# A change to a kernel

A Trainium2 kernel in raw Bass. Each change is traced through the code before it is run; then its result is given, and at the end why.

## The inputs

From the reference program:

~~~python
D_MODEL = 2048
BATCH = 1
SEQ = 256
DEPTH = 1
CHUNK = 64
Q_BLOCK = 128
N_MIXERS = 3
RMS_EPS = 1e-6
SB_HEADS = 16
SB_HEAD_DIM = D_MODEL // SB_HEADS
HG_HEADS = 16
HG_KEY_DIM = D_MODEL // HG_HEADS
HG_VAL_DIM = D_MODEL // HG_HEADS
HG_WIDTH = HG_HEADS * HG_KEY_DIM
MLA_HEADS = 16
MLA_NOPE = 128
MLA_ROPE = 64
MLA_V = 128
MLA_Q_RANK = 768
MLA_KV_RANK = 512
ROPE_THETA = 10000.0
D_FF = 4 * D_MODEL
MIX_WIDTH = D_MODEL
POOL_WIDTH = MIX_WIDTH // 2
POOL_WINDOWS = (2, 4, 8, 16)
POOL_GROUPS = len(POOL_WINDOWS)
POOL_GROUP_DIM = POOL_WIDTH // POOL_GROUPS
NSA_HEADS = 16
NSA_HEAD_DIM = (MIX_WIDTH - POOL_WIDTH) // NSA_HEADS
NSA_KV_GROUPS = 4
NSA_Q_PER_KV = NSA_HEADS // NSA_KV_GROUPS
KV_WIDTH = NSA_KV_GROUPS * NSA_HEAD_DIM
N_BRANCH = 3
CMP_BLOCK = 32
CMP_STRIDE = 16
CMP_HIDDEN = 256
SEL_BLOCK = 64
N_SEL = 8
WINDOW = 512
FORCE_SCORE = 1e4
IN_SPLITS = (POOL_WIDTH, NSA_HEADS * NSA_HEAD_DIM) + (KV_WIDTH,) * 6 + (NSA_HEADS * N_BRANCH,)
REL_BUCKETS = 32
def setup_inputs(seed=0):
    out = dict(first_inputs(seed))
    for name, value in second_inputs(seed + 1).items():
        if name != "x":
            out[name + "_2"] = value
    return out
def setup_inputs(seed=0):
    import zlib
    import numpy as np
    out = dict(_drawn_inputs(seed))
    spreads = {}
    factors = {'mix_norm_w_2': 2.977,
     'q_norm_w_2': 8.0,
     'k_norm_w_2': 8.0,
     'cmp_k_pos_2': 5.661,
     'cmp_k_b1_2': 35.467,
     'cmp_v_b1_2': 64.0,
     'pool_scale_2': 8.637,
     'ffn_norm_w_2': 16.879,
     'ple_norm_w_2': 64.0,
     'rel_bias_2': 2.975,
     'cmp_v_pos_2': 8.0}
    for name, (base, spread) in spreads.items():
        noise = np.random.default_rng([zlib.crc32(name.encode()), seed]).standard_normal(out[name].shape)
        drawn = base * np.exp(spread * noise) if base else spread * noise
        out[name] = __import__('jax').numpy.asarray(drawn.astype(out[name].dtype))
    for name, factor in factors.items():
        out[name] = (out[name] * factor).astype(out[name].dtype)
    return out
~~~

## The kernel

This version passes the check below. Parts that the changes do not touch are left out, as marked.

~~~python
from contextlib import ExitStack
import numpy as np
import concourse.bass as bass
from concourse import mybir
P = 128
F32 = mybir.dt.float32
U32 = mybir.dt.uint32
ALU = mybir.AluOpType
ACT = mybir.ActivationFunctionType
AX_X = mybir.AxisListType.X
S = 256
D = 2048
# ... lines 13 to 22 left out
G, R, DK = 4, 4, 64
# ... lines 24 to 28 left out
PH, NK, TOPK = 8, 128, 16
SLOTS = PH * TOPK
EG = 2
GROUPS = 4
# ... lines 33 to 55 left out
def host_constants():
# ... lines 57 to 62 left out
    neg = np.concatenate([strict, np.zeros((P, P), np.float32), strict], axis=1)
    iota = np.broadcast_to(np.arange(TOPK, dtype=np.float32), (P, TOPK))
    cst = np.concatenate([ident, tri, ones, flip, neg, iota], axis=1)
# ... lines 66 to 71 left out
    band = np.concatenate([band[:P], band[P:, :, P:]], axis=2)
# ... lines 73 to 84 left out
def build(nc, a, out, line_dram):
    with ExitStack() as ctx:
# ... lines 87 to 129 left out
        idx = gbc[:, 0:MT * SLOTS].bitcast(U32)
        gts = gbc[:, MT * SLOTS:2 * MT * SLOTS]
        idxc = place("idxc", GROUPS * EG, U32)[0]
        hcur = place("hcur", GROUPS * EG)[0]
        hgel = place("hgel", GROUPS * EG)[0]
        wcur = place("wcur", GROUPS * EG)[0]
# ... lines 136 to 205 left out
        ubuf = [[big[:, s * 2048:(s + 1) * 2048] for s in pair] for pair in ((0, 1), (2, 6), (3, 4), (5, 7))]
        vbuf = [[vrows[:, (g * 2 + b) * 2048:(g * 2 + b + 1) * 2048] for b in range(EG)] for g in range(GROUPS)]
        xn = tm
        diag = [[eacc[:, (g * EG + b) * P:(g * EG + b + 1) * P] for b in range(EG)] for g in range(GROUPS)]
# ... lines 210 to 276 left out
        diag_ready = [sem(f"diag_ready{g}") for g in range(GROUPS)]
        idx_copied = sem("idx_copied")
        u_landed = [sem(f"u_landed{g}") for g in range(GROUPS)]
        v_landed = [sem(f"v_landed{g}") for g in range(GROUPS)]
        dots_done = [sem(f"dots_done{g}") for g in range(GROUPS)]
        gelu_done = [sem(f"gelu_done{g}") for g in range(GROUPS)]
        v_done = [sem(f"v_done{g}") for g in range(GROUPS)]
# ... lines 284 to 298 left out
        def _(sp):
# ... lines 300 to 303 left out
            def job(j, w, n0, k0=0, width=512, d=0):
                rows = w.rearrange("(c p) n -> p c n", p=P)
                for q in range(4):
                    unit(j, q, v3(raw, q * 2048, 4, 512)[:, :, 0:width],
                         rows[:, k0 + 4 * q:k0 + 4 * q + 4, bass.ds(n0, width)], d=d)
# ... lines 309 to 322 left out
            for n in range(8):
# ... lines 324 to 327 left out
                if n == 2:
# ... lines 329 to 331 left out
                    for n4 in range(2):
                        sp.dma_start(Xp[n4], bass.AP(line_dram.tensor, n4 * 4 * 512, [[1, P], [512, 4], [1, TRI_W]])
                                     ).then_inc(xp_landed[n4], 16)
                if n == 4:
                    for n4 in range(2, 4):
                        wait_aux_evac(sp, X["flip"] + 3 * (n4 - 2) + 2)
                        sp.dma_start(Xp[n4 - 2], bass.AP(line_dram.tensor, n4 * 4 * 512, [[1, P], [512, 4], [1, TRI_W]])
# ... lines 339 to 362 left out
            for q in range(4):
                if q % 2 == 0:
                    sp.wait_ge(v_done[q // 2], MT * SLOTS // (GROUPS * EG) * EG + EG)
                unit(J_GATE, q, v3(raw, q * 2048, 4, 512), rows[:, 4 * q:4 * q + 4, 0:512])
            for g in range(2, GROUPS):
                sp.wait_ge(v_done[g], MT * SLOTS // (GROUPS * EG) * EG + EG)
# ... lines 369 to 378 left out
        def _(act):
# ... lines 380 to 647 left out
            def gelus(m, i, g):
                act.wait_ge(dots_done[g], EG * (m * per + 1) + i * EG)
                nc.scalar.activation(hgel[:, g * EG:(g + 1) * EG], hcur[:, g * EG:(g + 1) * EG], ACT.Gelu,
                                     scale=rstd[:, m:m + 1]).then_inc(gelu_done[g], 1)
            per = SLOTS // (GROUPS * EG)
            best_weights(0)
            for m in range(MT):
                if m == 0:
                    for i in range(per // 2):
                        for g in range(GROUPS):
                            gelus(0, i, g)
                            step = GROUPS * i + g
                            if step in (10, 18, 26):
                                best_weights((step - 2) // 8)
                with act.Fori((1 - m) * per // 2, per) as i:
                    for g in range(GROUPS):
# ... lines 664 to 682 left out
        def _(dve):
# ... lines 684 to 1110 left out
            def expert_numbers(m, hh):
                at_ = m * SLOTS + hh * SH
                V_.scalar_tensor_tensor(idx[:, at_:at_ + SH], i1, float(NK), i2, ALU.mult, ALU.add).then_inc(idx_ready, 1)
# ... lines 1114 to 1116 left out
            def expert_weights(m, hh):
# ... lines 1118 to 1120 left out
                at_ = m * SLOTS + hh * SH
# ... lines 1122 to 1184 left out
            per = SLOTS // (GROUPS * EG)
            def dots(m, i, g):
                dve.wait_ge(u_landed[g], 16 * EG * (m * per + 1) + i * (16 * EG))
                for b in range(EG):
                    V_.tensor_tensor_reduce(out=ubuf[g][b], in0=ubuf[g][b], in1=xn[:, m, :], scale=1.0,
                                            scalar=0.0, op0=ALU.mult, op1=ALU.add,
                                            accum_out=hcur[:, g * EG + b:g * EG + b + 1]).then_inc(dots_done[g], 1)
            def weights(m, i, g):
                dve.wait_ge(gelu_done[g], m * per + 1 + i)
                V_.tensor_tensor(wcur[:, g * EG:(g + 1) * EG], hgel[:, g * EG:(g + 1) * EG],
                                 gts[:, bass.ds(i * (GROUPS * EG) + (m * SLOTS + g * EG), EG)], ALU.mult
                                 ).then_inc(w_done, 1)
                dve.wait_ge(w_done, GROUPS * m * per + g + 1 + i * GROUPS)
                dve.wait_ge(v_done[g], EG * m * per + EG + i * EG)
                for b in range(EG):
                    V_.tensor_scalar(diag[g][b], ident, wcur[:, g * EG + b:g * EG + b + 1], None, ALU.mult
                                     ).then_inc(diag_ready[g], 1)
            for m in range(MT):
                if m == 0:
                    for i in range(per // 2):
                        for g in range(GROUPS):
# ... lines 1206 to 1208 left out
                            step = GROUPS * i + g
# ... lines 1210 to 1215 left out
                        weights(0, i, GROUPS - 1)
                with dve.Fori((1 - m) * per // 2, per) as i:
                    dots(m, i, 0)
                    for g in range(1, GROUPS):
                        dots(m, i, g)
                        weights(m, i, g - 1)
                    weights(m, i, GROUPS - 1)
                dve.wait_ge(v_done[GROUPS - 1], EG * (m + 1) * per + EG)
# ... lines 1224 to 1247 left out
        def _(pe):
# ... lines 1249 to 1634 left out
            def sum_rows(m, i, last=False):
                for g in range(GROUPS):
                    pe.wait_ge(v_landed[g], 16 * EG * (m * per + 1) + i * (16 * EG))
                    for b in range(EG):
                        pe.wait_ge(diag_ready[g], EG * m * per + b + 1 + i * EG)
                        for n in range(NT):
                            mm = nc.tensor.matmul(banks[4 * m + n][:, :], diag[g][b], vbuf[g][b][:, n * 512:n * 512 + 512],
                                                  start=False, stop=last and g == GROUPS - 1 and b == EG - 1)
                        mm.then_inc(v_done[g], 1)
            per = SLOTS // (GROUPS * EG)
            wait_aux_evac(pe, X["psc"] + 7)
            wait_acc_evac(pe, A_WQ + 2)
            wait_acc_evac(pe, A_WQ + 3)
            for m in range(MT):
                for n in range(NT):
                    nc.tensor.matmul(banks[4 * m + n][:, :], ident, xr[:, m, n * 512:n * 512 + 512], start=True, stop=False)
                with pe.Fori(0, per - 1) as i:
                    sum_rows(m, i)
                sum_rows(m, per - 1, last=True)
            pe.wait_ge(peer_added, 2)
            pe.wait_ge(ple_landed, 32)
            wait_aux_free(pe, X["pt"])
            turn(X["pt"], [((2 * c + m) * P, pin[:, m, c * P:(c + 1) * P]) for c in range(2) for m in range(MT)])
            turn_stream(X["norm4"], 0)
            for n in range(NT):
                rows_job(J_GATE + n, A_GATE + n)
                for m in range(MT):
                    k = X["pp"] + 2 * n + m
                    wait_aux_free(pe, k)
                    for c in range(2):
                        mm = nc.tensor.matmul(aux(k)[:, :], pT[:, c, m * P:(m + 1) * P], plew[:, c, n * 512:n * 512 + 512],
                                              start=c == 0, stop=c == 1)
                    mm.then_inc(aux_done, 1)
        @block.gpsimd
        def _(pool):
            nc.gpsimd.memset(idxc[:, :], 0).then_inc(split_done, 8)
            pool.wait_ge(qk_norm, 2)
            nc.gpsimd.memset(flat[:, :, :, NCMP:], 0.0).then_inc(pads_ready, 1)
            wait_aux_evac(pool, X["qt"] + 3)
            nc.gpsimd.memset(big[:, 3584:3840], 0.0).then_inc(pads_ready, 1)
            pool.wait_ge(parts_used, used(J_WQ + 3))
            per = SLOTS // (GROUPS * EG)
            for g in range(GROUPS):
                pool.sem_inc(v_done[g], EG)
            def take_experts(m, i, g):
                nc.gpsimd.tensor_copy(idxc[:, g * EG:(g + 1) * EG],
                                      idx[:, bass.ds(i * (GROUPS * EG) + (m * SLOTS + g * EG), EG)]
                                      ).then_inc(idx_copied, 1)
                pool.wait_ge(idx_copied, 1)
                pool.sem_clear(idx_copied)
            def rows_u(g):
                for b in range(EG):
                    nc.gpsimd.indirect_dma_start(
                        out=ubuf[g][b], out_offset=None, in_=a["peer_u"],
                        in_offset=bass.IndirectOffsetOnAxis(ap=idxc[:, g * EG + b:g * EG + b + 1], axis=0),
                    ).then_inc(u_landed[g], 16)
            def rows_v(g):
                for b in range(EG):
                    nc.gpsimd.indirect_dma_start(
                        out=vbuf[g][b], out_offset=None, in_=a["peer_v"],
                        in_offset=bass.IndirectOffsetOnAxis(ap=idxc[:, g * EG + b:g * EG + b + 1], axis=0),
                    ).then_inc(v_landed[g], 16)
            pool.wait_ge(idx_ready, 1)
            pool.wait_ge(scm_moved, 3)
            wait_aux_evac(pool, X["psc"] + 6)
            wait_aux_evac(pool, X["psc"] + 7)
            for g in range(GROUPS):
                take_experts(0, 0, g)
                rows_u(g)
                rows_v(g)
            def more_rows(m, i):
                for g in range(GROUPS):
                    pool.wait_ge(v_done[g], EG * m * per + EG + i * EG)
                    take_experts(m, i, g)
                    rows_u(g)
                    rows_v(g)
            with pool.Fori(1, per // 2) as i:
                more_rows(0, i)
            pool.wait_ge(idx_ready, 2)
            with pool.Fori(per // 2, per) as i:
                more_rows(0, i)
            pool.wait_ge(idx_ready, 3)
# ... lines 1717 to 1724 stand in the diff
            "cmp_k_b1": "cmp_k_b1_2", "cmp_k_w2": "cmp_k_w2_2", "cmp_v_pos": "cmp_v_pos_2", "cmp_v_w1": "cmp_v_w1_2",
            "cmp_v_b1": "cmp_v_b1_2", "cmp_v_w2": "cmp_v_w2_2", "pool_w": "pool_w_2", "pool_scale": "pool_scale_2",
            "w_out": "w_out_2", "ffn_norm_w": "ffn_norm_w_2", "peer_w_q": "peer_w_q_2",
            "peer_sub_keys": "peer_sub_keys_2", "peer_u": "peer_u_2", "peer_v": "peer_v_2",
            "ple_norm_w": "ple_norm_w_2", "ple_w_gate": "ple_w_gate_2", "ple_w_proj": "ple_w_proj_2"}
_WHOLE = {"final_norm": "final_norm", "rel_bias": "rel_bias_2"}
def kernel(**inputs):
    import concourse.bacc as bacc
    from concourse.bass_utils import run_bass_kernel_spmd
    nc = bacc.Bacc("TRN2", target_bir_lowering=False, num_devices=1)
    arrays, aps = {}, {}
    def give(name, x):
        x = np.ascontiguousarray(x)
        arrays[f"in_{name}"] = x
        aps[name] = nc.dram_tensor(f"in_{name}", x.shape, mybir.dt.from_np(x.dtype), kind="ExternalInput").ap()
    for name, given in _SQUEEZE.items():
        x = np.asarray(inputs[given])
        give(name, x.reshape(x.shape[2:] if name == "p" else x.shape[1:]))
    for name, given in _WHOLE.items():
        give(name, inputs[given])
    for name, x in host_constants().items():
        give(name, x)
    out = nc.dram_tensor("out", (S, D), F32, kind="ExternalOutput").ap()
    line_dram = nc.dram_tensor("line", (16, 512), F32, kind="Internal").ap()
    build(nc, aps, out, line_dram)
    r = run_bass_kernel_spmd(nc, [arrays], core_ids=[0])
    return r.results[0]["out"].reshape(1, S, D)
~~~

## The check

Each version is built for the chip and then run in the instruction-level simulator with its race detector on. The run must end, and the outputs must be finite and agree with the reference within bounds. A version can fail by a data race, a semaphore race, a deadlock, NaN or inf, wrong values, a read of memory that it has not written, or a refusal by the build. The simulator fills memory that was never written with NaN and refuses most reads of bytes that still belong to an earlier tile.

## Change 1, to the kernel above

~~~diff
--- before.py
+++ after.py
@@ -1717,8 +1717,25 @@
             with pool.Fori(0, per // 2) as i:
                 more_rows(1, i)
             pool.wait_ge(idx_ready, 4)
-            with pool.Fori(per // 2, per) as i:
+            with pool.Fori(per // 2, per - 1) as i:
                 more_rows(1, i)
+            chosen = [2 * SLOTS - GROUPS * EG + s for s in range(GROUPS * EG)]
+            for g in range(GROUPS):
+                pool.wait_ge(dots_done[g], EG * (2 * per - 1))
+                for b in range(EG):
+                    s = chosen[g * EG + b]
+                    nc.gpsimd.indirect_dma_start(
+                        out=ubuf[g][b], out_offset=None, in_=a["peer_u"],
+                        in_offset=bass.IndirectOffsetOnAxis(ap=idx[:, s:s + 1], axis=0),
+                    ).then_inc(u_landed[g], 16)
+            for g in range(GROUPS):
+                pool.wait_ge(v_done[g], EG * 2 * per)
+                for b in range(EG):
+                    s = chosen[g * EG + b]
+                    nc.gpsimd.indirect_dma_start(
+                        out=vbuf[g][b], out_offset=None, in_=a["peer_v"],
+                        in_offset=bass.IndirectOffsetOnAxis(ap=idx[:, s:s + 1], axis=0),
+                    ).then_inc(v_landed[g], 16)
 _SQUEEZE = {"x": "x", "sb_w_qkv": "sb_w_qkv", "sb_w_o": "sb_w_o", "norm_mix": "norm_mix", "norm_mlp": "norm_mlp",
             "mlp_w1": "mlp_w1", "mlp_w2": "mlp_w2", "p": "p_2", "mix_norm_w": "mix_norm_w_2", "w_in": "w_in_2",
             "q_norm_w": "q_norm_w_2", "k_norm_w": "k_norm_w_2", "cmp_k_pos": "cmp_k_pos_2", "cmp_k_w1": "cmp_k_w1_2",
~~~

### Trace

1. The hunk, in order.
   - The last Pool loop becomes `pool.Fori(per // 2, per - 1)`, so one trip of `more_rows(1, i)` is dropped.
   - `chosen` lists eight static columns of `idx`.
   - The first added `for g` waits on `dots_done[g]` and gathers `peer_u` rows into `ubuf[g][b]`, incrementing `u_landed[g]`.
   - The second waits on `v_done[g]` and gathers `peer_v` rows into `vbuf[g][b]`, incrementing `v_landed[g]`.
   - Both take offsets from `idx` in place of `idxc`. No buffer or semaphore is added.

2. Trip counts. `SLOTS = 8*16 = 128` and `per = 128 // 8 = 16`. With S = 256 and P = 128, MT is 2, so there are 32 global trips t = 0..31. The loop now runs i = 8..14, ending at t = 30. The added code must be t = 31. For each group it issues two U and two V gathers of 16 each, the same totals as `rows_u` and `rows_v`. Final `u_landed[g]` and `v_landed[g]` are 32*32 = 1024. The last DVE wait is `16*2*(16+1) + 15*32` = 544 + 480 = 1024, and PE's last wait is equal. The counts agree.

3. Are the columns right? `chosen` starts at 256 - 8 = 248 and entry `g*EG + b` is 248 + 2g + b. The dropped trip would have copied from `i*8 + (128 + 2g)` = 120 + 128 + 2g = 248 + 2g, two columns. They are identical. The largest is 255, within the 256 columns of `idx = gbc[:, 0:MT * SLOTS]`.

4. Is `idx` written before the gathers read it, and with integers? `expert_numbers` writes `idx[:, at_:at_ + SH]` through the U32 view and increments `idx_ready`. Pool passes `pool.wait_ge(idx_ready, 4)` before the loop, and these columns belong to the last half of m = 1. The offset operand is a [128, 1] U32 SBUF column, as `idxc[:, k:k+1]` was. The start is a constant, so no register-held offset reaches the offset operand. `gts` occupies the next 256 columns of `gbc`, so `expert_weights` does not touch these bytes. The Trainium skill's DMA page places indirect DMAs on GpSimd, which is where they are issued.
   Could a later writer reuse `idx` while the gather reads it? Final V consumption follows `v_landed` = 1024, so `v_done` = 66 follows both gathers; the final U gather precedes the dots that feed the last `diag`. Printed end waits, such as the SP and DVE ones, use 66.

5. What does the U wait prove? `dots` increments `dots_done[g]` once per b, two per trip. The ACT wait `EG * (m * per + 1) + i * EG` = 2(t + 1) confirms this. The new wait is `EG * (2 * per - 1)` = 62, that is t = 0..30 complete. The `tensor_tensor_reduce` reads and writes `ubuf[g][b]` and both accesses are complete at its increment. Nothing else printed touches `ubuf` in this phase: gelu reads `hcur`, and PE reads `diag` and `vbuf`. Overwriting `ubuf` at 62 is therefore ordered.

6. What does the V wait prove? `mm.then_inc(v_done[g], 1)` stands in the b loop, two per trip, above the initial `pool.sem_inc(v_done[g], EG)`. The value after t = 30 is 2 + 62 = 64. The new wait is `EG * 2 * per` = 64. The dropped trip's wait was 32 + 2 + 30 = 64. So `vbuf[g]` is free when it is overwritten.

7. The early U gather loses an implication: before, `u_landed` for t meant that PE had finished t - 1. Which small buffers relied on it?
   - `hcur[g]`: dots at t = 31 overwrite what gelu read at t = 30. DVE executes `weights(m, 14, g)` for every g, each with `dve.wait_ge(gelu_done[g], 16 + 1 + 14)` = 31, before trip 15 begins. Gelu t = 30 has finished reading.
   - `hgel[g]`: gelu t = 31 waits for `dots_done[g]` = 64. Those dots follow DVE's `dve.wait_ge(w_done, ...)` of t = 30, so the multiply that read `hgel` is complete.
   - `diag[g]`: `weights` at t = 31 waits by itself on `v_done[g]` >= 32 + 2 + 30 = 64 before writing.

8. `wcur[g]` is the remaining one. Its t = 31 write precedes that `v_done` wait, and the t = 30 `tensor_scalar` reads it. Can the write overtake the read? Both are on DVE, whose queue the skill calls strict FIFO. Moreover the write waits for `gelu_done[g]` = 32, which follows `dots_done[g]` = 64 from dots issued after that `tensor_scalar`. The VectorE page says the next op does not start until the pipe empties; it warns about read-after-write visibility, and this is write-after-read. The round trip through ACT separates the pair as well. The suspicion closes.

9. Semaphore races. Can a t = 31 increment of `u_landed[g]` satisfy the t = 30 wait of 992? The new gathers start after `dots_done[g]` = 62, whose dots had already passed that wait. For `v_landed[g]`, the new gathers follow `v_done[g]` = 64, after PE passed 992. Can `dots_done[g]` move past 62 while Pool waits? The next increment needs `u_landed[g]` = 1024, which Pool has yet to cause. `idx_copied` is not used in the new code, and its last clear stays inside `take_experts`.

10. Deadlock. Pool now waits for `dots_done[3]` = 62 before any V gather of t = 31. The t = 30 dots need U rows issued by the loop's last trip, plus earlier `weights`, whose `v_done` waits at t = 30 ask for 62, meaning PE through t = 29. None needs a t = 31 gather. Then PE finishes t = 30 from V rows already issued, `v_done` reaches 64 for each g, and the V gathers follow. DVE at t = 31 needs `u_landed`, already issued, and `v_done` = 64. There is no cycle.

11. Outstanding gathers. At most the eight V gathers of t = 30 and the eight U gathers of t = 31 overlap; the opening loop already issues sixteen without a wait between groups. The old `idxc` columns are not rewritten while t = 30 gathers may read them, which is safer than before.

12. Weighing. The riskiest new access is the U gather overwriting `ubuf[g][b]` before PE has finished t = 30. It is closed by `pool.wait_ge(dots_done[g], EG * (2 * per - 1))`, with DVE's own `gelu_done`, `w_done` and `v_done` waits covering the small buffers. Residual risk lies in how the detector treats the same-engine `wcur` pair and in a direct `idx` column as offset. The forecast is a pass.

Verdict before the run: it passes the check (chance of passing: 87 in 100).

### Result

The version passed the check. It also gave the right result on a Trainium2 chip.

## Why change 1 passed

A near version failed with a data race:

~~~text
RaceCondition: Single-core race (core 0)
WRITE(idxc_81) without proper synchronization with prior op READ(idxc_81) that updates v_landed0 to 976, but this WRITE only waited on v_landed0 >= 960.
Prior Instruction I-17831 :  PL DMACopy out=[dt.float32@vrows_52_set:[[16384, 128], [1, 2048]]] in=[dt.float32@in_peer_v_set:[[2048, 16384], [1, 2048]], dt.uint32@idxc_81_set:[[8, 128], [1, 1]], R[Pool_last_index_17829]] queue=qPoolDynamic mode=Copy oob_is_err=True cce_op=AluOpType.bypass single_packet=False ant_dge_precooked=False  update:S[v_landed0]+=16
[cut]
~~~

From that version to this one:

~~~diff
--- before.py
+++ after.py
@@ -1720,11 +1720,21 @@
             with pool.Fori(per // 2, per - 1) as i:
                 more_rows(1, i)
+            chosen = [2 * SLOTS - GROUPS * EG + s for s in range(GROUPS * EG)]
             for g in range(GROUPS):
                 pool.wait_ge(dots_done[g], EG * (2 * per - 1))
-                take_experts(1, per - 1, g)
-                rows_u(g)
+                for b in range(EG):
+                    s = chosen[g * EG + b]
+                    nc.gpsimd.indirect_dma_start(
+                        out=ubuf[g][b], out_offset=None, in_=a["peer_u"],
+                        in_offset=bass.IndirectOffsetOnAxis(ap=idx[:, s:s + 1], axis=0),
+                    ).then_inc(u_landed[g], 16)
             for g in range(GROUPS):
                 pool.wait_ge(v_done[g], EG * 2 * per)
-                rows_v(g)
+                for b in range(EG):
+                    s = chosen[g * EG + b]
+                    nc.gpsimd.indirect_dma_start(
+                        out=vbuf[g][b], out_offset=None, in_=a["peer_v"],
+                        in_offset=bass.IndirectOffsetOnAxis(ap=idx[:, s:s + 1], axis=0),
+                    ).then_inc(v_landed[g], 16)
 _SQUEEZE = {"x": "x", "sb_w_qkv": "sb_w_qkv", "sb_w_o": "sb_w_o", "norm_mix": "norm_mix", "norm_mlp": "norm_mlp",
             "mlp_w1": "mlp_w1", "mlp_w2": "mlp_w2", "p": "p_2", "mix_norm_w": "mix_norm_w_2", "w_in": "w_in_2",
~~~

The place that could most easily break is the offset table of the early `peer_u` gathers. They now start at `dots_done[g]` >= 62, before `v_done[g]` reaches 64, so the `peer_v` gathers of trip t = 30 may still be reading their offsets in `idxc`.

In the near version `take_experts(1, per - 1, g)` stood right after that wait and wrote `idxc`. Its message, from the race detector, names that pair: I-17831 reads `idxc` and takes `v_landed0` to 976, the first of the two t = 30 V gathers of group 0 (30*32 = 960, plus 16), while the WRITE had waited only for 960. The 960 fits Pool's own t = 30 wait, `v_done[0]` >= 62, which implies PE through t = 29. `dots_done[0]` says nothing of the t = 30 V gathers.

This version writes nothing there: `ap=idx[:, s:s + 1]` reads columns 248 to 255 of `idx`, complete at `pool.wait_ge(idx_ready, 4)`. No printed line rewrites `idx` before the gathers land.

In the passing kernel `take_experts` is protected by `v_done[g]` >= 64, which implies that both V gathers landed. The rule, from the message: a compute write must wait for the completion of the DMA that reads the same bytes.

The trace in hindsight. The forecast was right. Step 4 decides it, with step 11's remark that `idxc` is not rewritten.

Step 11, "which is safer than before", is false: the dropped trip rewrote `idxc` only after `v_done[g]` >= 64, so it was ordered as well. Step 11 also says "At most the eight V gathers of t = 30 and the eight U gathers of t = 31 overlap": when group 0's t = 31 U gathers start, t = 30 U gathers of groups 1 to 3 may still be in flight; the ceiling of sixteen stands. Its "without a wait between groups" is also loose: `take_experts` in the opening loop waits on `idx_copied` for each group, though on no gather.

Step 8, "the next op does not start until the pipe empties", omits the VectorE page's exception that an op not held starts earlier.

Step 4's remark on `expert_weights` rested on left-out lines. The pass settles the direct `idx` offset for this kernel.

To carry over. When a gather is moved ahead of the wait that used to precede it, check whether its offset table is rewritten while earlier gathers, including those on other semaphores, still read it; reading offsets from a finished table that nothing rewrites removes that write.
